# A change to a kernel

A Trainium2 kernel in raw Bass. Each change is traced through the code before it is run; then its result is given, and at the end why.

## The inputs

From the reference program:

~~~python
D_MODEL = 1024
BATCH = 1
SEQ = 256
DEPTH = 2
DEC_BATCH = 8
DEC_SEQ = 1
PAST_LEN = 2048
PAGE_SIZE = 128
HEAD_DIM = 64
D_A = 3 * D_MODEL // 8
D_B = D_MODEL // 4
D_C = D_MODEL - D_A - D_B
N_HEADS_B = D_B // HEAD_DIM
CONV_A = 3
CONV_C = 31
CHUNK = 128
D_IN = 3 * D_A + 2 * D_B + 2 * D_C
D_PLE = 256
D_FF = 11 * D_MODEL // 4
N_EXPERTS = 8
TOP_K = 2
D_EXPERT = 2 * D_MODEL
N_DENSE = (DEPTH + 1) // 2
N_MOE = DEPTH // 2
EPS = 1e-6
kernel_name = 'hybrid_conv_chunkmlp_conformer_decoder_step'
_drawn_inputs = setup_inputs
def setup_inputs(seed: int = 0) -> dict:
    key = jax.random.key(seed)
    ks = iter(jax.random.split(key, 40))
    f32 = jnp.float32
    def nrm(shape, scale):
        return jax.random.normal(next(ks), shape, f32) * scale
    def gain(shape):
        return 1.0 + nrm(shape, 0.05)
    return {
        'x_prompt': nrm((BATCH, SEQ, D_MODEL), 1.0),
        'x_sample': nrm((DEC_BATCH, DEC_SEQ, D_MODEL), 1.0),
        'state_conv_a': nrm((DEPTH, DEC_BATCH, CONV_A - 1, D_A), 1.0),
        'state_conv_c': nrm((DEPTH, DEC_BATCH, CONV_C - 1, D_C), 1.0),
        'p_prompt': nrm((DEPTH, BATCH, SEQ, D_PLE), 1.0),
        'p_sample': nrm((DEPTH, DEC_BATCH, DEC_SEQ, D_PLE), 1.0),
        'g_mix': gain((DEPTH, D_MODEL)),
        'w_in': nrm((DEPTH, D_MODEL, D_IN), D_MODEL ** -0.5),
        'w_conv_a': nrm((DEPTH, CONV_A, D_A), CONV_A ** -0.5),
        'w_s': nrm((DEPTH, N_HEADS_B, CHUNK, CHUNK), CHUNK ** -0.5),
        'b_s': 1.0 + nrm((DEPTH, N_HEADS_B, CHUNK), 0.1),
        'g_ln_b': gain((DEPTH, D_B)),
        'b_ln_b': nrm((DEPTH, D_B), 0.02),
        'w_conv_c': nrm((DEPTH, CONV_C, D_C), CONV_C ** -0.5),
        'b_conv_c': nrm((DEPTH, D_C), 0.02),
        'g_ln_c': gain((DEPTH, D_C)),
        'b_ln_c': nrm((DEPTH, D_C), 0.02),
        'g_out': gain((DEPTH, D_MODEL)),
        'w_o': nrm((DEPTH, D_MODEL, D_MODEL), D_MODEL ** -0.5),
        'g_ffn': gain((DEPTH, D_MODEL)),
        'w_ff_gate': nrm((N_DENSE, D_MODEL, D_FF), D_MODEL ** -0.5),
        'w_ff_up': nrm((N_DENSE, D_MODEL, D_FF), D_MODEL ** -0.5),
        'w_ff_down': nrm((N_DENSE, D_FF, D_MODEL), D_FF ** -0.5),
        'w_router': nrm((N_MOE, D_MODEL, N_EXPERTS), D_MODEL ** -0.5),
        'w_ex_gate': nrm((N_MOE, N_EXPERTS, D_MODEL, D_EXPERT), D_MODEL ** -0.5),
        'w_ex_up': nrm((N_MOE, N_EXPERTS, D_MODEL, D_EXPERT), D_MODEL ** -0.5),
        'w_ex_down': nrm((N_MOE, N_EXPERTS, D_EXPERT, D_MODEL), D_EXPERT ** -0.5),
        'g_ple': gain((DEPTH, D_MODEL)),
        'w_ple_gate': nrm((DEPTH, D_MODEL, D_MODEL), D_MODEL ** -0.5),
        'w_ple_proj': nrm((DEPTH, D_PLE, D_MODEL), D_PLE ** -0.5),
        'g_final': gain((D_MODEL,)),
    }
def setup_inputs(seed=0):
    import zlib
    import numpy as np
    out = dict(_drawn_inputs(seed))
    spreads = {}
    factors = {'b_ln_b': 2.878, 'b_ln_c': 2.879, 'g_ple': 5.619}
    for name, (base, spread) in spreads.items():
        noise = np.random.default_rng([zlib.crc32(name.encode()), seed]).standard_normal(out[name].shape)
        drawn = base * np.exp(spread * noise) if base else spread * noise
        out[name] = __import__('jax').numpy.asarray(drawn.astype(out[name].dtype))
    for name, factor in factors.items():
        out[name] = (out[name] * factor).astype(out[name].dtype)
    return out
~~~

## The kernel

This version passes the check below. Parts that the changes do not touch are left out, as marked.

~~~python
from contextlib import ExitStack
import concourse.bass as bass
from concourse import mybir
F32 = mybir.dt.float32
I32 = mybir.dt.int32
ALU = mybir.AluOpType
ACT = mybir.ActivationFunctionType
AX_X = mybir.AxisListType.X
P = 128
D_MODEL, SEQ, DEPTH, NB = 1024, 256, 2, 8
HEAD = 64
D_A, D_B = 3 * D_MODEL // 8, D_MODEL // 4
D_C = D_MODEL - D_A - D_B
TAPS_A, TAPS_C = 3, 31
D_PLE, D_FF, N_EXP, D_EXP = 256, 11 * D_MODEL // 4, 8, 2 * D_MODEL
EPS = 1e-6
T = SEQ + NB
KD = D_MODEL // P
CA, CB, CC = D_A // P, D_B // P, D_C // P
NHEAD = D_B // HEAD
CHUNKS = SEQ // P
KF, KE, KP = D_FF // P, D_EXP // P, D_PLE // P
TT = CHUNKS + 1
TOKS = [P] * CHUNKS + [NB]
CAP = 96
ROUNDS = -(-T // CAP)
UNITS = ROUNDS * N_EXP
WBLOCKS = 32
RING = 6
PRE_MOE = (2 * (KD * (3 * CA + 2 * CB + 2 * CC) + KP * KD + KD * KD) + 3 * KF * KD + KD * KD) // WBLOCKS
UNIT_SLOTS = 3 * KE * KD // WBLOCKS
GU_SLOTS = 2 * KE * KD // WBLOCKS
TAIL_SLOTS = KD * KD // WBLOCKS
SLOTS = PRE_MOE + N_EXP * UNIT_SLOTS + TAIL_SLOTS
assert UNIT_SLOTS % RING == 0
PAR = {}
_at = 0
for _name, _n in (("g_mix", KD), ("g_ln_b", CB), ("b_ln_b", CB), ("b_conv_c", CC), ("g_ln_c", CC),
                  ("b_ln_c", CC), ("g_out", KD), ("g_ffn", KD), ("g_ple", KD), ("g_final", KD),
                  ("w_conv_a", CA * TAPS_A), ("w_conv_c", CC * TAPS_C), ("b_s", CB * P), ("w00", CB),
                  ("w_sT", NHEAD * P), ("w_router", KD * N_EXP)):
    PAR[_name] = (_at, _n)
    _at += _n
NPAR = _at
NST_A, NST_C = CA * NB * (TAPS_A - 1), CC * NB * (TAPS_C - 1)
N_ZC, N_ZAB = 2 * CC, 3 * CA + 2 * CB
BASE = []
_at = 0
for _l in range(DEPTH):
    _b = {}
    for _name, _n in (("zc", N_ZC), ("zab", N_ZAB), ("pp", KD), ("wo", KD),
                      ("ff", 2 * KF if _l == 0 else 0), ("down", KD if _l == 0 else 0), ("ple", KD)):
        _b[_name] = _at
        _at += _n
    BASE.append(_b)
BANKS = 4
def build(nc, wstream, x_in, p_in, par_in, state_in, y_out, a_prompt, a_sample, c_prompt, c_sample, v_sample):
    with ExitStack() as ctx:
        def sb(name, shape, dt=F32):
            return ctx.enter_context(nc.sbuf_tensor(name, shape, dt))
        def sem(name):
            return ctx.enter_context(nc.semaphore(name))
        ring = sb("ring", [P, RING, WBLOCKS, P])
        h = sb("h", [P, KD, T])
        gh = sb("gh", [P, KD, T])
        sq = sb("sq", [P, KD, T])
# ... lines 67 to 84 left out
        before = sb("before", [P, P])
        ident = sb("ident", [P, P])
        eps = sb("eps", [P, 1])
        iota = sb("iota", [P, CAP])
        lt8 = sb("lt8", [P, N_EXP, N_EXP])
        yn = work[:, 0:KD * T].rearrange("p (c t) -> p c t", t=T)
# ... lines 91 to 95 left out
        _o = TT * D_MODEL
        xg = work[:, _o:_o + KD * CAP].rearrange("p (c t) -> p c t", t=CAP)
        _o += KD * CAP
        hexp = work[:, _o:_o + KE * CAP].rearrange("p (c t) -> p c t", t=CAP)
        cv = sb("cv", [P, CC, T])
        lnb = sb("lnb", [P, CB, T])
        small = sb("small", [P, 2048])
        yT = cv[:, :, :].rearrange("p c t -> p (c t)")[:, 0:KD * CAP].rearrange("p (c t) -> p c t", t=CAP)
        ytok = small[0:CAP, 0:D_MODEL]
        GT = rstd2
        onehot = vtok[:, :, :].rearrange("p j d -> p (j d)")[:, 0:TT * CAP].rearrange("p (j t) -> p j t", t=CAP)
        gated = sb("gated", [P, TT, CAP])
        _s = [D_MODEL]
        def cut(*shape):
            n = 1
            for k in shape:
                n *= k
            v = small[:, _s[0]:_s[0] + n]
            _s[0] += n
            return v if len(shape) == 1 else v.rearrange(
                "p (a b) -> p a b", b=shape[1]) if len(shape) == 2 else v.rearrange(
                "p (a b c) -> p a b c", b=shape[1], c=shape[2])
# ... lines 118 to 125 left out
        top = cut(5, TT)
        place = cut(TT, UNITS + 1)
        member = cut(TT, UNITS + 1)
        weight = cut(TT, UNITS + 1)
        most = cut(1)
        flag = sb("flag", [1, 1], I32)
        assert _s[0] <= 2048
        bank = [ctx.enter_context(nc.psum_tensor(f"bank{i}", [P, 512], F32)) for i in range(8)]
        def col(l, name, i=0):
            o = PAR[name][0] + i
            return par[:, l, o:o + 1]
        def cols(l, name):
            o, n = PAR[name]
            return par[:, l, o:o + n]
        consts = sem("consts_ready")
        loaded = [sem(f"layer_inputs_loaded_{l}") for l in range(DEPTH)]
        x_loaded = sem("x_loaded")
        landed = [sem(f"slot_landed_{i}") for i in range(RING)]
        slots_used = sem("slots_used")
        over_landed = [sem(f"overflow_slot_landed_{i}") for i in range(RING)]
        over_used = sem("overflow_slots_used")
        acc_ready = sem("acc_ready")
        acc_evac = sem("acc_evacuated")
# ... lines 149 to 151 left out
        L = [{n: sem(f"{n}_{l}") for n in (
# ... lines 153 to 156 left out
            "gh_ple", "sq_ple", "ms_ple", "root_ple", "sig_ple", "tails", "w_sT", "y_fin_sq", "y_fin_h")}
            for l in range(DEPTH)]
        F = {n: sem(n) for n in ("ms_fin", "root_fin", "y_fin", "normed", "turned", "ntok", "logits",
                                 "exp_in", "exp_out", "member", "ranks")}
        M = [{n: sem(f"{n}_{k}") for n in (
            "onehot", "gated", "gathered", "xg", "gu_ready", "silu", "gu_free", "gt_turned", "gt", "down",
            "yT", "y_turned", "ytok", "sc_ready", "sc_free")} for k in ("moe", "over")]
        block = ctx.enter_context(nc.Block())
        @block.sync
        def _(sp):
            sp.dma_start(h[:, :, :], x_in).then_inc(x_loaded, 16)
            def layer_inputs(l):
                sp.dma_start(par[:, l, :], par_in[l]).then_inc(loaded[l], 16)
                sp.dma_start(sta[:, l], state_in[l, :, 0:NST_A].rearrange(
                    "p (c b k) -> p c b k", c=CA, b=NB)).then_inc(loaded[l], 16)
                sp.dma_start(stc[:, l], state_in[l, :, NST_A:NST_A + NST_C].rearrange(
                    "p (c b k) -> p c b k", c=CC, b=NB)).then_inc(loaded[l], 16)
                sp.dma_start(pe_in[:, l], p_in[l]).then_inc(loaded[l], 16)
            def load(slot, pos):
                sp.dma_start(ring[:, pos], wstream[slot].rearrange("p (w n) -> p w n", n=P)).then_inc(landed[pos], 16)
            layer_inputs(0)
            for s in range(RING):
                load(s, s)
            layer_inputs(1)
            turns = (PRE_MOE + N_EXP * UNIT_SLOTS) // RING
            with sp.Fori(1, turns) as n:
                for pos in range(RING):
                    sp.wait_ge(slots_used, n * RING + (pos + 1 - RING))
                    sp.dma_start(ring[:, pos], wstream[bass.ds(n * RING + pos, 1)].rearrange(
                        "s p (w n) -> p (s w) n", n=P)).then_inc(landed[pos], 16)
            for s in range(turns * RING, PRE_MOE + N_EXP * UNIT_SLOTS):
                sp.wait_ge(slots_used, s - RING + 1)
                load(s, s % RING)
            sp.wait_ge(flag_ready, 1)
            some = sp.value_load(flag[0:1, 0:1], min_val=0, max_val=1)
            with sp.If(some > 0):
                sp.wait_ge(slots_used, PRE_MOE + N_EXP * UNIT_SLOTS)
                with sp.Fori(0, ROUNDS - 1) as r:
                    with sp.Fori(0, N_EXP) as e:
                        for j in range(UNIT_SLOTS):
                            pos = (PRE_MOE + j) % RING
                            sp.wait_ge(over_used, r * (N_EXP * UNIT_SLOTS) + e * UNIT_SLOTS + (j + 1))
                            sp.dma_start(ring[:, pos], wstream[bass.ds(e * UNIT_SLOTS + (PRE_MOE + j), 1)].rearrange(
                                "s p (w n) -> p (s w) n", n=P)).then_inc(over_landed[pos], 16)
                sp.wait_ge(over_used, (ROUNDS - 1) * N_EXP * UNIT_SLOTS + RING)
            for s in range(SLOTS - TAIL_SLOTS, SLOTS):
                sp.wait_ge(slots_used, s - RING + 1)
                load(s, s % RING)
        @block.gpsimd
        def _(pool):
            for d, t in ones.items():
                pool.memset(t[:, :], 1.0 / d).then_inc(consts, 1)
            pool.memset(eps[:, :], EPS).then_inc(consts, 1)
            pool.memset(ident[:, :], 0.0).then_inc(consts, 1)
            pool.memset(before[:, :], 1.0).then_inc(consts, 1)
            pool.memset(lt8[:, :, :], 1.0).then_inc(consts, 1)
            pool.memset(apad[:, :, 0:TAPS_A - 1], 0.0).then_inc(consts, 1)
            pool.memset(cpad[:, :, 0:TAPS_C - 1], 0.0).then_inc(consts, 1)
            pool.iota(iota[:, :], [[1, CAP]], base=0, channel_multiplier=0,
                      allow_small_or_imprecise_dtypes=True).then_inc(consts, 1)
            n = len(ones) + 7
            pool.wait_ge(consts, n)
            pool.affine_select(out=ident[:, :], in_=ident[:, :], compare_op=ALU.not_equal, fill=1.0,
                               base=0, pattern=[[-1, P]], channel_multiplier=1).then_inc(consts, 1)
            pool.affine_select(out=before[:, :], in_=before[:, :], compare_op=ALU.is_gt, fill=0.0,
                               base=0, pattern=[[1, P]], channel_multiplier=-1).then_inc(consts, 1)
            pool.affine_select(out=lt8[:, :, :], in_=lt8[:, :, :], compare_op=ALU.is_gt, fill=0.0,
                               base=0, pattern=[[1, N_EXP], [-1, N_EXP]], channel_multiplier=0).then_inc(consts, 1)
            for l in range(DEPTH):
                pool.wait_ge(loaded[l], 64)
                v = cols(l, "w_sT").rearrange("p (h t) -> p h t", t=P)
                pool.affine_select(out=v, in_=v, compare_op=ALU.is_ge, fill=0.0, base=0,
                                   pattern=[[0, NHEAD], [1, P]], channel_multiplier=-1).then_inc(L[l]["w_sT"], 1)
            for l in range(DEPTH):
                S = L[l]
                pool.wait_ge(S["glu"], 2 * CC)
                pool.dma_start(c_prompt[l], cpad[:, :, SEQ:SEQ + TAPS_C - 1]).then_inc(stored, 16)
                pool.dma_start(c_sample[l], xc[:, :, :, :]).then_inc(stored, 16)
                pool.wait_ge(S["ln_b"], CB)
                pool.dma_start(v_sample[l], lnb[:, :, SEQ:T]).then_inc(stored, 16)
                pool.wait_ge(S["y_a"], 1)
                pool.dma_start(a_prompt[l], apad[:, :, SEQ:SEQ + TAPS_A - 1]).then_inc(stored, 16)
                pool.dma_start(a_sample[l], xa[:, :, :, :]).then_inc(stored, 16)
                pool.wait_ge(stored, 80 * (l + 1))
                pool.nop().then_inc(S["tails"], 1)
            for c in range(0, KD, 4):
                pool.wait_ge(F["y_fin"], c + 4)
                pool.dma_start(y_out[:, c:c + 4, :], yn[:, c:c + 4, :]).then_inc(stored, 16)
            pool.wait_ge(stored, 16 * (5 * DEPTH + 2))
        def route(pe):
            pe.wait_ge(F["normed"], KD)
            for j in range(TT):
                for half in range(2):
                    b = (2 * j + half) % BANKS
                    if 2 * j + half >= BANKS:
                        pe.wait_ge(F["ntok"], 2 * j + half - BANKS + 1)
                    for c in range(4):
                        k = half * 4 + c
                        mm = pe.transpose(bank[b][0:TOKS[j], c * P:(c + 1) * P], gh[:, k, j * P:j * P + TOKS[j]],
                                          ident[:, :])
                    mm.then_inc(F["turned"], 1)
            wr = cols(1, "w_router").rearrange("p (k e) -> p k e", e=N_EXP)
            for j in range(TT):
                for k in range(KD):
                    mm = pe.matmul(bank[5][0:TOKS[j], j * N_EXP:(j + 1) * N_EXP], gh[:, k, j * P:j * P + TOKS[j]],
                                   wr[:, k, :], start=(k == 0), stop=(k == KD - 1))
            mm.then_inc(F["logits"], 1)
            pe.wait_ge(F["member"], 1)
            for j in range(TT + 1):
                n = TOKS[j] if j < TT else P
                for i in range(min(j, TT - 1) + 1):
                    w = before if i == j else ones[1]
                    mm = pe.matmul(bank[6][0:n, j * N_EXP:(j + 1) * N_EXP], w[0:TOKS[i], 0:n],
                                   member[0:TOKS[i], i, 0:N_EXP], start=(i == 0), stop=(i == min(j, TT - 1)))
            mm.then_inc(F["ranks"], 1)
        def experts(pe, S, units, slot_landed, slot_used, turn, prior):
            def gather():
                for k in range(KD):
                    for j in range(TT):
                        mm = pe.matmul(bank[2 + k // 4][:, (k % 4) * CAP:(k % 4 + 1) * CAP],
                                       ntok[0:TOKS[j], j, k * P:(k + 1) * P], onehot[0:TOKS[j], j, :],
                                       start=(j == 0), stop=(j == TT - 1))
                    if k % 4 == 3:
                        mm.then_inc(S["gathered"], 1)
            def turn_back(u):
                pe.wait_ge(S["yT"], 2 * u + 2)
                for k in range(KD):
                    mm = pe.transpose(bank[2 + k // 4][0:CAP, (k % 4) * P:(k % 4 + 1) * P], yT[:, k, :], ident[:, :])
                    if k % 4 == 3:
                        mm.then_inc(S["y_turned"], 1)
            def add_back(u, ks, last=None):
                for k in ks:
                    if k == 0:
                        pe.wait_ge(S["gt"], u + 1)
                        pe.wait_ge(S["ytok"], 2 * u + 2)
                    pe.wait_ge(S["sc_free"], KD * u + (k + 1))
                    pe.matmul(bank[6 + k % 2][:, 0:T], ytok[:, k * P:(k + 1) * P], GT[0:CAP, :],
                              start=True, stop=True).then_inc(S["sc_ready"], 1)
            pe.wait_ge(S["onehot"], 1)
            gather()
            with pe.Fori(0, units) as u:
                for j in range(UNIT_SLOTS):
                    pos = (PRE_MOE + j) % RING
                    if j < GU_SLOTS:
                        if j == 0:
                            pe.wait_ge(S["xg"], 2 * u + 2)
                        pe.wait_ge(S["gu_free"], GU_SLOTS * u + (j + 1))
                    elif j == GU_SLOTS:
                        pe.wait_ge(S["gu_free"], GU_SLOTS * u + (GU_SLOTS + 2))
                    pe.wait_ge(slot_landed[pos], u * (16 * (UNIT_SLOTS // RING)) + 16 * turn(j))
                    for w in range(WBLOCKS):
                        if j < GU_SLOTS:
                            i, k = divmod(w, KD)
                            mm = pe.matmul(bank[j % 2][:, i * CAP:(i + 1) * CAP], ring[:, pos, w, :], xg[:, k, :],
                                           start=(k == 0), stop=(k == KD - 1))
                        else:
                            d, k = divmod((j - GU_SLOTS) * WBLOCKS + w, KE)
                            mm = pe.matmul(bank[4 + d // 4][:, (d % 4) * CAP:(d % 4 + 1) * CAP], ring[:, pos, w, :],
                                           hexp[:, k, :], start=(k == 0), stop=(k == KE - 1))
                            if k == KE - 1 and d % 4 == 3:
                                mm.then_inc(S["down"], 1)
                        if w == 0:
                            mm.then_inc(slot_used, 1)
                    if j < GU_SLOTS:
                        mm.then_inc(S["gu_ready"], 1)
                    if j == 1:
                        turn_back(u)
                    elif j == 2:
                        add_back(u, range(0, 4))
                    elif j == 3:
                        add_back(u, range(4, 8))
                    elif j == 6:
                        pe.wait_ge(S["sc_free"], KD * u + (KD + 1))
                        for i in range(TT):
                            mm = pe.transpose(bank[6][0:CAP, i * P:i * P + TOKS[i]], gated[0:TOKS[i], i, :],
                                              ident[0:TOKS[i], 0:TOKS[i]])
                        mm.then_inc(S["gt_turned"], 1)
                    elif j == GU_SLOTS - 1:
                        pe.wait_ge(S["onehot"], u + 2)
                        gather()
            turn_back(units)
            add_back(units, range(KD))
        @block.tensor
        def _(pe):
            used = [0]
            def dense_blocks(n_blocks_done, n):
                for b in range(n_blocks_done, n_blocks_done + n):
                    s, w = divmod(b, WBLOCKS)
                    if w == 0:
                        pe.wait_ge(landed[s % RING], 16 * (s // RING + 1))
                    yield ring[:, s % RING, w, :], w == 0 and 0 < s < SLOTS - TAIL_SLOTS
            def project(first_chunk, n_chunks, rhs, k_waits=None):
                for i in range(n_chunks):
                    c = first_chunk + i
                    if c >= BANKS:
                        pe.wait_ge(acc_evac, c - BANKS + 1)
                    for k, (w, tell) in enumerate(dense_blocks(used[0], len(rhs))):
                        if i == 0 and k_waits:
                            pe.wait_ge(*k_waits[k])
                        mm = pe.matmul(bank[c % BANKS][:, 0:T], w, rhs[k], start=(k == 0), stop=(k == len(rhs) - 1))
                        if tell:
                            mm.then_inc(slots_used, 1)
                    mm.then_inc(acc_ready, 1)
                    used[0] += len(rhs)
            def average(out, d, srcs, signal, waits=None):
                for k, s in enumerate(srcs):
                    if waits:
                        pe.wait_ge(waits[0], waits[1] + k)
                    mm = pe.matmul(out[:, 0:T], ones[d][:, :], s, start=(k == 0), stop=(k == len(srcs) - 1))
                mm.then_inc(signal, 1)
            ghs = [gh[:, k, :] for k in range(KD)]
            ghs_mix = [gh_mix[:, k, :] for k in range(KD)]
            pe.wait_ge(consts, len(ones) + 10)
            for l in range(DEPTH):
                S, B = L[l], BASE[l]
                average(bank[4], D_MODEL, [sq[:, k, :] for k in range(KD)], S["ms_mix"], (S["sq_mix"], 1))
                project(B["zc"], N_ZC, ghs_mix, [(S["gh_mix"], k + 1) for k in range(KD)])
                project(B["zab"], 2 * CB, ghs_mix)
                average(bank[5], D_B, [zb[:, c, :] for c in range(CB)], S["mean_b"], (S["gelu"], 1))
                project(B["zab"] + 2 * CB, 2, ghs_mix)
                pe.wait_ge(S["sq_b"], 1)
                average(bank[5], D_B, [sq[:, c, :] for c in range(CB)], S["var_b"])
                project(B["zab"] + 2 * CB + 2, 3 * CA - 2, ghs_mix)
                pe.wait_ge(S["ln_b"], CB)
                for t in range(CHUNKS):
                    for c in range(CB):
                        mm = pe.transpose(bank[5][:, (t * CB + c) * P:(t * CB + c + 1) * P],
                                          lnb[:, c, t * P:(t + 1) * P], ident[:, :])
                mm.then_inc(S["vt"], 1)
                average_c = [cv[:, c, :] for c in range(CC)]
                pe.wait_ge(S["taps"], 1)
                average(bank[4], D_C, average_c, S["mean_c"])
                pe.wait_ge(loaded[l], 64)
                project(B["pp"], 4, [pe_in[:, l, k, :] for k in range(KP)])
                pe.wait_ge(S["vtok"], 1)
                pe.wait_ge(S["w_sT"], 1)
                wsT = cols(l, "w_sT").rearrange("p (h t) -> p h t", t=P)
                for t in range(CHUNKS):
                    for c in range(CB):
                        for j in range(2):
                            mm = pe.matmul(bank[6 + t][:, (c * 2 + j) * P:(c * 2 + j + 1) * P],
                                           vtok[:, t, c * P:(c + 1) * P], wsT[:, 2 * c + j, :], start=True, stop=True)
                mm.then_inc(S["mixed"], 1)
                pe.wait_ge(S["sq_c"], 1)
                average(bank[5], D_C, [sq[:, CB + c, :] for c in range(CC)], S["var_c"])
                project(B["pp"] + 4, KD - 4, [pe_in[:, l, k, :] for k in range(KP)])
                at = 0
                for g, (d, n) in enumerate(((D_A, CA), (D_B, CB), (D_C, CC))):
                    pe.wait_ge(S["ys_sq"], g + 1)
                    average(bank[4 + g], d, [sq[:, at + c, :] for c in range(n)], S["y_ms"])
                    at += n
                project(B["wo"], KD, [yn[:, k, :] for k in range(KD)], [(S["yn"], k + 1) for k in range(KD)])
                average(bank[4], D_MODEL, [sq[:, k, :] for k in range(KD)], S["ms_ffn"], (S["sq_ffn"], 1))
                if l == 0:
                    project(B["ff"], 2 * KF, ghs, [(S["gh_ffn"], k + 1) for k in range(KD)])
                    project(B["down"], KD, [hid[:, k, :] for k in range(KF)], [(S["hid"], k + 1) for k in range(KF)])
                else:
                    route(pe)
                    experts(pe, M[0], N_EXP, landed, slots_used, lambda j: (PRE_MOE + j) // RING + 1, 1)
                    pe.wait_ge(flag_ready, 1)
                    some = pe.value_load(flag[0:1, 0:1], min_val=0, max_val=1)
                    with pe.If(some > 0):
                        experts(pe, M[1], UNITS - N_EXP, over_landed, over_used, lambda j: j // RING + 1, 0)
                    used[0] += N_EXP * UNIT_SLOTS * WBLOCKS
                average(bank[4], D_MODEL, [sq[:, k, :] for k in range(KD)], S["ms_ple"], (S["sq_ple"], 1))
                project(B["ple"], KD, ghs, [(S["gh_ple"], k + 1) for k in range(KD)])
            average(bank[4], D_MODEL, [sq[:, k, :] for k in range(KD)], F["ms_fin"], (L[1]["y_fin_sq"], 1))
        def gu_halves(j):
            return bank[j % 2][:, 0:4 * CAP].rearrange("p (f g t) -> p g f t", g=2, t=CAP)
        sg = sig[:, :, 0:2 * CAP].rearrange("p b (f t) -> p b f t", t=CAP)
        def expert_gates(act, S, units):
            with act.Fori(0, units) as u:
                for j in range(GU_SLOTS):
                    act.wait_ge(S["gu_ready"], GU_SLOTS * u + (j + 1))
                    act.wait_ge(S["gu_free"], GU_SLOTS * u + (j + 1))
                    nc.scalar.activation(sg[:, j % 2], gu_halves(j)[:, 0], ACT.Silu).then_inc(S["silu"], 1)
        @block.scalar
        def _(act):
            def root_of(src, dst, ready, signal):
                act.wait_ge(*ready)
                nc.scalar.activation(dst[:, :], src[:, 0:T], ACT.Sqrt, bias=eps[:, :]).then_inc(signal, 1)
            act.wait_ge(consts, len(ones) + 10)
            act.wait_ge(x_loaded, 16)
            for k in range(KD):
                nc.scalar.activation(sq[:, k, :], h[:, k, :], ACT.Square).then_inc(L[0]["sq_mix"], 1)
            for l in range(DEPTH):
                S, B = L[l], BASE[l]
                root_of(bank[4], root, (S["ms_mix"], 1), S["root_mix"])
                for c in range(CC):
                    act.wait_ge(acc_evac, B["zc"] + 2 * c + 2)
                    nc.scalar.activation(sig[:, c % 2, :], pp[:, 2 * c + 1, :], ACT.Sigmoid).then_inc(S["sigmoid_zc"], 1)
                    if c == 0:
                        continue
                    if c == 1:
                        act.wait_ge(S["glu"], 2)
                for c in range(CB):
                    act.wait_ge(acc_evac, B["zab"] + c + 1)
                    nc.scalar.activation(zb[:, c, :], ycat[:, c, :], ACT.Gelu_apprx_tanh).then_inc(S["gelu"], 1)
                for c in range(CB, 2 * CB):
                    act.wait_ge(acc_evac, B["zab"] + c + 1)
                    nc.scalar.activation(zb[:, c, :], ycat[:, c, :], ACT.Gelu_apprx_tanh).then_inc(S["gelu"], 1)
                act.wait_ge(S["xc_b"], 1)
                nc.scalar.activation(sq[:, 0:CB, :], lnb[:, :, :], ACT.Square).then_inc(S["sq_b"], 1)
                root_of(bank[5], root, (S["var_b"], 1), S["root_b"])
# ... lines 461 to 493 left out
                else:
# ... lines 495 to 499 left out
                    with act.If(some > 0):
                        expert_gates(act, M[1], UNITS - N_EXP)
                    for k in range(KD):
                        act.wait_ge(S["gh_ple"], k + 1)
# ... lines 504 to 516 left out
        def route_tokens(dve, link, S):
# ... lines 518 to 547 left out
            v.tensor_tensor(top[:, 2, :], top[:, 1, :], top[:, 0, :], ALU.subtract).then_inc(F["exp_in"], 1)
            for r in range(ROUNDS + 1):
                n = min(N_EXP, UNITS + 1 - r * N_EXP)
                i = v.tensor_tensor(member[:, :, r * N_EXP:r * N_EXP + n], first[:, :, 0:n], second[:, :, 0:n], ALU.add)
            i.then_inc(F["member"], 1)
# ... lines 553 to 558 left out
            link(v.tensor_tensor(second, second, top[:, 1, :].unsqueeze(2).to_broadcast(full), ALU.mult))
            for r in range(ROUNDS + 1):
                n = min(N_EXP, UNITS + 1 - r * N_EXP)
                i = v.tensor_tensor(weight[:, :, r * N_EXP:r * N_EXP + n], first[:, :, 0:n], second[:, :, 0:n], ALU.add)
            link(i)
            dve.wait_ge(F["ranks"], 1)
            link(v.memset(place, 0.0))
            for r in range(ROUNDS + 1):
                n = min(N_EXP, UNITS + 1 - r * N_EXP)
                for j in range(TT):
                    v.tensor_scalar(place[0:TOKS[j], j, r * N_EXP:r * N_EXP + n],
                                    bank[6][0:TOKS[j], j * N_EXP:j * N_EXP + n], float(r * CAP), None, ALU.subtract)
            link(v.tensor_reduce(most[0:1, :], bank[6][0:1, TT * N_EXP:(TT + 1) * N_EXP], AX_X, ALU.max))
            v.tensor_scalar(flag[0:1, 0:1], most[0:1, :], float(CAP), None, ALU.is_gt).then_inc(flag_ready, 1)
            dve.wait_ge(flag_ready, 1)
        def expert_rows(dve, S, units, first_unit):
            v = nc.vector
            def one_hot(u, what, out):
                for j in range(TT):
                    n = TOKS[j]
                    i = v.tensor_scalar(out[0:n, j, :], iota[0:n, :], place[0:n, j, bass.ds(u, 1)],
                                        what[0:n, j, bass.ds(u, 1)], ALU.is_equal, ALU.mult)
                return i
            def sums(u, ks):
                for k in ks:
                    dve.wait_ge(S["sc_ready"], KD * u + (k + 1))
                    v.tensor_tensor(h[:, k, :], h[:, k, :], bank[6 + k % 2][:, 0:T], ALU.add).then_inc(S["sc_free"], 1)
            def rows_out(u):
                for half in range(2):
                    dve.wait_ge(S["y_turned"], 2 * u + (half + 1))
                    v.tensor_copy(ytok[:, half * 512:(half + 1) * 512], bank[2 + half][0:CAP, :]).then_inc(S["ytok"], 1)
            def rows_in(u):
                for half in range(2):
                    dve.wait_ge(S["gathered"], 2 * u + (half + 1))
                    v.tensor_copy(xg[:, half * 4:half * 4 + 4, :].rearrange("p c t -> p (c t)"),
                                  bank[2 + half][:, 0:4 * CAP]).then_inc(S["xg"], 1)
            for half in range(2):
                v.memset(yT[:, half * 4:half * 4 + 4, :], 0.0).then_inc(S["yT"], 1)
            v.memset(GT[0:CAP, :], 0.0).then_inc(S["gt"], 1)
            one_hot(first_unit, member, onehot).then_inc(S["onehot"], 1)
            dve.wait_ge(S["gt"], 1)
            for i in range(2):
                dve.nop().then_inc(S["gu_free"], 1)
                dve.nop().then_inc(S["sc_free"], 1)
            if first_unit:
                for i in range(RING):
                    dve.nop().then_inc(over_used, 1)
            rows_in(0)
            with dve.Fori(0, units) as u:
                one_hot(u + (first_unit + 1), member, onehot).then_inc(S["onehot"], 1)
                one_hot(u + first_unit, weight, gated).then_inc(S["gated"], 1)
                for j in range(GU_SLOTS):
                    dve.wait_ge(S["silu"], GU_SLOTS * u + (j + 1))
                    v.tensor_tensor(hexp[:, 2 * j:2 * j + 2, :], sg[:, j % 2], gu_halves(j)[:, 1], ALU.mult).then_inc(
                        S["gu_free"], 1)
                    if j == 1:
                        rows_out(u)
                    elif j == 2:
                        sums(u, range(0, 4))
                    elif j == 3:
                        sums(u, range(4, 8))
                    elif j == 6:
                        dve.wait_ge(S["gt_turned"], u + 1)
                        v.tensor_copy(GT[0:CAP, :], bank[6][0:CAP, 0:T]).then_inc(S["gt"], 1)
                rows_in(u + 1)
                for half in range(2):
                    dve.wait_ge(S["down"], 2 * u + (half + 1))
                    v.tensor_copy(yT[:, half * 4:half * 4 + 4, :].rearrange("p c t -> p (c t)"),
                                  bank[4 + half][:, 0:4 * CAP]).then_inc(S["yT"], 1)
            rows_out(units)
            sums(units, range(KD))
        @block.vector
        def _(dve):
            steps = [0]
            def link(ins):
                steps[0] += 1
                ins.then_inc(dve_step, 1)
                dve.wait_ge(dve_step, steps[0])
            def tick(ins):
                steps[0] += 1
                ins.then_inc(dve_step, 1)
                return steps[0]
            def gain(l, name, k, signal, dst=gh):
                nc.vector.tensor_scalar(dst[:, k, :], h[:, k, :], col(l, name, k), None, ALU.mult).then_inc(signal, 1)
            def reciprocal_root(ready, dst=rstd):
                dve.wait_ge(*ready)
                link(nc.vector.reciprocal(dst[:, :], root[:, :]))
            def evacuate(chunk, dst, scale=rstd):
                dve.wait_ge(acc_ready, chunk + 1)
                nc.vector.tensor_tensor(dst, bank[chunk % BANKS][:, 0:T], scale[:, :], ALU.mult).then_inc(acc_evac, 1)
            def add_to_h(chunk, k):
                dve.wait_ge(acc_ready, chunk + 1)
                nc.vector.tensor_tensor(h[:, k, :], h[:, k, :], bank[chunk % BANKS][:, 0:T], ALU.add).then_inc(acc_evac, 1)
                dve.wait_ge(acc_evac, chunk + 1)
            dve.wait_ge(consts, len(ones) + 10)
            dve.wait_ge(x_loaded, 16)
            dve.wait_ge(loaded[0], 64)
            for k in range(KD):
                gain(0, "g_mix", k, L[0]["gh_mix"], gh_mix)
            for l in range(DEPTH):
                S, B = L[l], BASE[l]
                dve.wait_ge(loaded[l], 64)
                if l:
                    dve.wait_ge(L[l - 1]["tails"], 1)
                nc.vector.tensor_copy(xa[:, :, :, 0:TAPS_A - 1], sta[:, l])
                link(nc.vector.tensor_copy(xc[:, :, :, 0:TAPS_C - 1], stc[:, l]))
                reciprocal_root((S["root_mix"], 1))
                wc = cols(l, "w_conv_c").rearrange("p (c k) -> p c k", k=TAPS_C)
                for c in range(CC):
                    evacuate(B["zc"] + 2 * c, pp[:, 2 * c, :])
                    evacuate(B["zc"] + 2 * c + 1, pp[:, 2 * c + 1, :])
                    dve.wait_ge(S["sigmoid_zc"], c + 1)
                    dve.wait_ge(acc_evac, B["zc"] + 2 * c + 1)
# ... lines 672 to 699 left out
                def some_taps(n):
                    for _ in range(n):
                        next(taps, None)
# ... lines 703 to 767 left out
                                                bs[:, c, 0:1], ALU.mult, ALU.add)
                link(i)
                dve.wait_ge(S["gelu"], 2 * CB)
                nc.vector.tensor_tensor(ycat[:, CA:CA + CB, :], ycat[:, CA:CA + CB, :], zb[:, CB:2 * CB, :],
                                        ALU.mult).then_inc(S["y_b"], 1)
                for k in range(4, KD):
                    dve.wait_ge(acc_ready, B["pp"] + k + 1)
                    nc.vector.tensor_copy(pp[:, k, :], bank[(B["pp"] + k) % BANKS][:, 0:T]).then_inc(acc_evac, 1)
                dve.wait_ge(S["y_b"], 1)
                dve.wait_ge(S["y_c"], CC)
                at = 0
                for g, n in enumerate((CA, CB, CC)):
                    reciprocal_root((S["y_root"], g + 1))
                    for c in range(at, at + n):
                        nc.vector.scalar_tensor_tensor(yn[:, c, :], ycat[:, c, :], col(l, "g_out", c), rstd[:, :],
                                                       ALU.mult, ALU.mult).then_inc(S["yn"], 1)
                    at += n
                for k in range(KD):
                    add_to_h(B["wo"] + k, k)
                    gain(l, "g_ffn", k, S["gh_ffn"])
                reciprocal_root((S["root_ffn"], 1))
                if l == 0:
                    for f in range(KF):
                        if f >= 2:
                            dve.wait_ge(S["silu"], f - 1)
                        evacuate(B["ff"] + 2 * f, up[:, f % 2, :])
                        evacuate(B["ff"] + 2 * f + 1, hid[:, f, :])
                        dve.wait_ge(acc_evac, B["ff"] + 2 * f + 2)
                        dve.wait_ge(S["silu"], f + 1)
                        nc.vector.tensor_tensor(hid[:, f, :], hid[:, f, :], sig[:, f % 2, :], ALU.mult).then_inc(
                            S["hid"], 1)
                    for k in range(KD):
                        add_to_h(B["down"] + k, k)
                        gain(l, "g_ple", k, S["gh_ple"])
                else:
                    route_tokens(dve, link, S)
                    expert_rows(dve, M[0], N_EXP, 0)
                    dve.wait_ge(flag_ready, 1)
                    some = dve.value_load(flag[0:1, 0:1], min_val=0, max_val=1)
                    with dve.If(some > 0):
                        expert_rows(dve, M[1], UNITS - N_EXP, N_EXP)
                    dve.wait_ge(M[0]["sc_free"], KD * (N_EXP + 1) + 2)
                    for k in range(KD):
                        gain(l, "g_ple", k, S["gh_ple"])
                reciprocal_root((S["root_ple"], 1))
                for k in range(KD):
                    if k >= 2:
                        dve.wait_ge(S["sig_ple"], k - 1)
                    evacuate(B["ple"] + k, up[:, k % 2, :])
                    dve.wait_ge(S["sig_ple"], k + 1)
                    link(nc.vector.tensor_tensor(pp[:, k, :], pp[:, k, :], sig[:, k % 2, :], ALU.mult))
                    if l + 1 < DEPTH:
                        link(nc.vector.tensor_tensor(h[:, k, :], h[:, k, :], pp[:, k, :], ALU.add))
                        gain(l + 1, "g_mix", k, L[l + 1]["gh_mix"], gh_mix)
                    else:
                        nc.vector.tensor_tensor(h[:, k, :], h[:, k, :], pp[:, k, :], ALU.add).then_inc(S["y_fin_h"], 1)
            reciprocal_root((F["root_fin"], 1))
            dve.wait_ge(L[DEPTH - 1]["y_fin_h"], KD)
            for k in range(KD):
                nc.vector.scalar_tensor_tensor(yn[:, k, :], h[:, k, :], col(0, "g_final", k), rstd[:, :], ALU.mult,
                                               ALU.mult).then_inc(F["y_fin"], 1)
def _blocks(w, order=None):
    import numpy as np
    k, n = w.shape
    b = w.reshape(k // P, P, n // P, P).transpose(2, 0, 1, 3)
    if order is not None:
        b = b[np.asarray(order)]
    return b.reshape(-1, P, P)
def _features(a):
    import numpy as np
    lead = a.shape[:-1]
    b = a.reshape(*lead, a.shape[-1] // P, P)
    return np.moveaxis(np.moveaxis(b, -1, 0), -1, 1)
def kernel(**inputs):
    import numpy as np
    import concourse.bacc as _bacc
    from concourse.bass_utils import run_bass_kernel_spmd as _run
    a = {k: np.asarray(v) for k, v in inputs.items()}
    ca = list(range(CA))
    o_gc, o_xa, o_b, o_c = CA, 2 * CA, 3 * CA, 3 * CA + 2 * CB
    in_order = [o_c + CC * j + c for c in range(CC) for j in range(2)]
    in_order += [o_b + CB + c for c in range(CB)] + [o_b + c for c in range(CB)]
    in_order += [o for c in ca for o in (o_gc + c, o_xa + c)] + ca
    def gate_up(g, u):
        b = np.stack([_blocks(g).reshape(-1, KD, P, P), _blocks(u).reshape(-1, KD, P, P)], axis=1)
        return b.reshape(-1, P, P)
# ... lines 854 to 866 left out
    def tokens(prompt, sample):
        return _features(np.concatenate([prompt.reshape(SEQ, -1), sample.reshape(NB, -1)]))
# ... lines 869 to 894 left out
    aps = [nc.dram_tensor(n, v.shape, F32, kind="ExternalInput").ap() for n, v in arrays.items()]
    aps += [nc.dram_tensor(n, s, F32, kind="ExternalOutput").ap() for n, s in outs.items()]
    build(nc, *aps)
    r = _run(nc, [arrays], core_ids=[0]).results[0]
    def rows(v, lead):
        v = np.moveaxis(np.moveaxis(v, 1, -1), 0, -1)
        return np.ascontiguousarray(v.reshape(*lead, -1))
# ... lines 902 to 908 left out
~~~

## The check

Each version is built for the chip and then run in the instruction-level simulator with its race detector on. The run must end, and the outputs must be finite and agree with the reference within bounds. A version can fail by a data race, a semaphore race, a deadlock, NaN or inf, wrong values, a read of memory that it has not written, or a refusal by the build. The simulator fills memory that was never written with NaN and refuses most reads of bytes that still belong to an earlier tile. The race detector takes semaphore waits and drains, with what follows from them, as order. Queue order serves between TensorE's matmuls and transposes, except in the row-tile case below; on another engine it does not order a compute instruction's write after an earlier compute instruction's read, whatever the distance. It also counts as data races, when nothing orders them, two engines on one PSUM bank and 32-partition quadrant, reads included; two matmuls from different row tiles of one tiling mode into one bank and quadrant; and two Pool instructions in which different Q7 cores both read or both write the same 16 partitions, the cores being counted from each operand's start partition. A wait on an engine's compute instruction covers its earlier compute instructions. Most reads of SBUF or PSUM bytes last written under another tensor's name are refused, padding included.

## Change 1, to the kernel above

~~~diff
--- before.py
+++ after.py
@@ -22,7 +22,7 @@
 KF, KE, KP = D_FF // P, D_EXP // P, D_PLE // P
 TT = CHUNKS + 1
 TOKS = [P] * CHUNKS + [NB]
-CAP = 96
+CAP = 72
 ROUNDS = -(-T // CAP)
 UNITS = ROUNDS * N_EXP
 WBLOCKS = 32
@@ -195,10 +195,10 @@
                     with sp.Fori(0, N_EXP) as e:
                         for j in range(UNIT_SLOTS):
                             pos = (PRE_MOE + j) % RING
-                            sp.wait_ge(over_used, r * (N_EXP * UNIT_SLOTS) + e * UNIT_SLOTS + (j + 1))
+                            sp.wait_ge(over_used, r * (N_EXP * UNIT_SLOTS) + e * UNIT_SLOTS + (j + 2))
                             sp.dma_start(ring[:, pos], wstream[bass.ds(e * UNIT_SLOTS + (PRE_MOE + j), 1)].rearrange(
                                 "s p (w n) -> p (s w) n", n=P)).then_inc(over_landed[pos], 16)
-                sp.wait_ge(over_used, (ROUNDS - 1) * N_EXP * UNIT_SLOTS + RING)
+                sp.wait_ge(over_used, (ROUNDS - 1) * N_EXP * UNIT_SLOTS + RING + 1)
             for s in range(SLOTS - TAIL_SLOTS, SLOTS):
                 sp.wait_ge(slots_used, s - RING + 1)
                 load(s, s % RING)
@@ -269,7 +269,7 @@
                     mm = pe.matmul(bank[6][0:n, j * N_EXP:(j + 1) * N_EXP], w[0:TOKS[i], 0:n],
                                    member[0:TOKS[i], i, 0:N_EXP], start=(i == 0), stop=(i == min(j, TT - 1)))
             mm.then_inc(F["ranks"], 1)
-        def experts(pe, S, units, slot_landed, slot_used, turn, prior):
+        def experts(pe, S, units, slot_landed, slot_used, turn):
             def gather():
                 for k in range(KD):
                     for j in range(TT):
@@ -278,10 +278,12 @@
                                        start=(j == 0), stop=(j == TT - 1))
                     if k % 4 == 3:
                         mm.then_inc(S["gathered"], 1)
-            def turn_back(u):
+            def turn_back(u, tell=False):
                 pe.wait_ge(S["yT"], 2 * u + 2)
                 for k in range(KD):
                     mm = pe.transpose(bank[2 + k // 4][0:CAP, (k % 4) * P:(k % 4 + 1) * P], yT[:, k, :], ident[:, :])
+                    if k == 0 and tell:
+                        mm.then_inc(slot_used, 1)
                     if k % 4 == 3:
                         mm.then_inc(S["y_turned"], 1)
             def add_back(u, ks, last=None):
@@ -334,7 +336,7 @@
                     elif j == GU_SLOTS - 1:
                         pe.wait_ge(S["onehot"], u + 2)
                         gather()
-            turn_back(units)
+            turn_back(units, tell=True)
             add_back(units, range(KD))
         @block.tensor
         def _(pe):
@@ -412,11 +414,11 @@
                     project(B["down"], KD, [hid[:, k, :] for k in range(KF)], [(S["hid"], k + 1) for k in range(KF)])
                 else:
                     route(pe)
-                    experts(pe, M[0], N_EXP, landed, slots_used, lambda j: (PRE_MOE + j) // RING + 1, 1)
+                    experts(pe, M[0], N_EXP, landed, slots_used, lambda j: (PRE_MOE + j) // RING + 1)
                     pe.wait_ge(flag_ready, 1)
                     some = pe.value_load(flag[0:1, 0:1], min_val=0, max_val=1)
                     with pe.If(some > 0):
-                        experts(pe, M[1], UNITS - N_EXP, over_landed, over_used, lambda j: j // RING + 1, 0)
+                        experts(pe, M[1], UNITS - N_EXP, over_landed, over_used, lambda j: j // RING + 1)
                     used[0] += N_EXP * UNIT_SLOTS * WBLOCKS
                 average(bank[4], D_MODEL, [sq[:, k, :] for k in range(KD)], S["ms_ple"], (S["sq_ple"], 1))
                 project(B["ple"], KD, ghs, [(S["gh_ple"], k + 1) for k in range(KD)])
@@ -627,6 +629,7 @@
                                   bank[4 + half][:, 0:4 * CAP]).then_inc(S["yT"], 1)
             rows_out(units)
             sums(units, range(KD))
+            dve.wait_ge(S["sc_free"], KD * (units + 1) + 2)
         @block.vector
         def _(dve):
             steps = [0]
@@ -806,7 +809,6 @@
                     some = dve.value_load(flag[0:1, 0:1], min_val=0, max_val=1)
                     with dve.If(some > 0):
                         expert_rows(dve, M[1], UNITS - N_EXP, N_EXP)
-                    dve.wait_ge(M[0]["sc_free"], KD * (N_EXP + 1) + 2)
                     for k in range(KD):
                         gain(l, "g_ple", k, S["gh_ple"])
                 reciprocal_root((S["root_ple"], 1))
~~~

### Trace

1. The diff, hunk by hunk.
 - `CAP` 96→72. This resizes `xg`, `hexp`, `yT`, `ytok`, `onehot`, `gated`, `iota`, `sg` and `gu_halves`. `ROUNDS`=ceil(264/72)=4 (was 3), `UNITS`=32 (was 24), and `place`, `member`, `weight` become TT×33.
 - The SP overflow loads wait on `over_used` at `j + 2`; the closing wait becomes `RING + 1`.
 - `experts` loses the argument `prior`.
 - `turn_back` gains `tell`, one increment of `slot_used` on its first transpose; the final call sets it.
 - Both calls of `experts` drop the last argument.
 - `expert_rows` ends with a wait on its own `sc_free`; the wait after the If goes.

2. Shapes. D_C=384, so CC=3 and `cv` has 792 elements; `yT` takes 8·72=576. `onehot` takes 216 of `vtok`. `gu_halves` takes 288 columns of one bank, as (f=2, g=2, t=72), matching `i` 0..3 at `i * CAP`. `xg` and `hexp` shrink inside `work`. The cuts in `small` grow by 3·3·8=72 elements. The last cuts total 15+297+1=313 after 1024, leaving 711 for the cuts whose lines are left out, so that sum cannot be formed.

3. PE operands at 72. The `yT` transpose gives [72,128] in `bank[2 + k // 4][0:CAP, ...]`; the reader `bank[2 + half][0:CAP, :]` takes the same 72 rows and all 512 columns. The gated transposes fill rows 0:72, columns 0..263 of bank 6, and `GT` copies exactly these. `add_back` contracts `ytok[0:72]` with `GT[0:CAP, :]`, both from partition 0. The Trainium skill's PSUM page says a write sets bits across its whole quadrant, so partitions 72..95 get bits too. Nobody reads them, and matmuls into them begin with `start`.

4. Indices. Round loops run r=0..4, with n=8,8,8,8,1. The highest prefetch in M[1] is u=23: 23+8+1=32, inside 33; `weight` reaches 31. At r=4 the place is rank−288, with ranks at most 263, so no match. Four rounds hold 288 ≥ 264 tokens.

5. Is the overflow now taken? 264 tokens with two experts each make 528 assignments, 66 per expert on average; more than 72 for some expert is likely. The overflow must therefore be traced as live.

6. Can SP enter it? `sp.wait_ge(slots_used, PRE_MOE + N_EXP * UNIT_SLOTS)`: PRE_MOE=1056/32=33, UNIT_SLOTS=12, so 129. Dense slots 1..32 tell: 32. M[0] tells 8·12=96: 128. Without more this would hang. The new `tell` on `turn_back(8)` makes 129. That transpose waits `yT` ≥ 18; DVE gives 2+16=18. Reached. It also follows all ring matmuls of M[0] on TensorE, so every ring position is free.

7. Do earlier loads suffer from the extra count? The highest ordinary wait is for tail slot 130: 125. The extra increment comes after 128. Harmless.

8. Overflow loads. Let G be the overflow slot. Reuse of slot G−6 needs slot G−5's first matmul, hence G−4 PE increments, plus 6 DVE nops: G+2, which is `j + 2`.
 - G=0..4 wait 2..6, met by the nops.
 - G=5 waits 7, met by slot 0's first matmul, whose load is already issued.
 - Middle, G=100: 102 = 6+96, so slot 95's first matmul, after slot 94's reads.
 - Last, G=287: 289 = 6+283, slot 282's first matmul.
 - Closing wait: 3·96+7=295; supply 6+288+1=295. It is met by the tell and protects the tail loads from the overflow slots' reads.

9. Can PE and nop increments of `over_used` trade places? PE's first one follows `S["xg"]` ≥ 2, whose copies come after the six nops on DVE. The sets are ordered, so no wait is ambiguous.

10. Landing counts: pos=(33+j)%6. j=0 and j=6 share pos 3; PE waits 32u+16 and 32u+32. Each position has one load in flight, because the next waits for use of the former. Last: 32·23+32=768 equals 48 loads' share, 48·16. Tail slots use `landed`, separate: slot 129, pos 3, 16·22.

11. The boundary between M[0] and M[1] on DVE. Supply of `sc_free`: 2+8·9=74, the value awaited at the end; for M[1] 2+8·25=202, awaited 202.
 - `h`: M[1]'s first sum and the later `gain` read sums that DVE itself wrote; each waits on the right set. The removed wait covered M[0] only, and this one replaces it in both branches.
 - `xg`: `rows_in(8)` wrote it; `rows_in(0)` of M[1] rewrites it. The wait at 74 covers the earlier instruction.
 - `yT` memset: readers `turn_back(8)` closed by `y_turned` 18.
 - `GT` memset and `ytok`: readers closed by `sc_ready` 72.
 - `onehot`: reader gather closed by `gathered` 18. `gated`: by `gt_turned` 8.

12. Banks in M[1]. The first gather writes banks 2 and 3 after `onehot` ≥ 1, which follows `rows_out(8)` on DVE. At j=0 banks 0 and 1 follow `xg`, after all earlier multiplies; those followed ACT's `silu`. Banks 4 and 5 at j=8 need `gu_free` 8u+10, after the previous `yT` copies. Bank 6 at j=6 needs `sc_free` 8u+9: nops 2, sum index 8u+6 done, the last on bank 6. That same wait orders PE after `gated`, written earlier in the iteration.

13. Per unit inside M[1]: the gather at j=7 rewrites banks 2 and 3; `add_back` at j=2 already waited `ytok` 2u+2, hence `rows_out(u)`. The final PLE matmuls wait on `gh_ple` or on its squares, after every M[1] read. Does ACT overwrite `sg` early? `gu_free` 8u+j+1 means the multiply two before is done; at M[1]'s start the wait at 74 precedes the nops. Closed. ACT's own load of `some` is in left-out lines.

14. Weighing: the riskiest new activity is the overflow's ring reuse and its entry, closed by `mm.then_inc(slot_used, 1)` with counts 129 and 295, and by the `sc_free` wait at 74 and 202. The unseen cuts of `small` are the residual doubt. The forecast is that the version passes.

Verdict before the run: it passes the check (chance of passing: 86 in 100).

### Result

The version passed the check.

## Why change 1 passed

A near version failed with a data race:

~~~text
RaceCondition: Single-core race (core 0)
READ(h) without proper synchronization with prior op WRITE(h) which is DVE instruction #1565, but this READ is only synchronized with DVE instructions through #1564.
Prior Instruction I-5148 : DVE TensorTensor wait:S[sc_ready_over]>=199 out=[dt.float32@h_set+1584:[[2112, 128], [1, 264]]] in=[dt.float32@h_set+1584:[[2112, 128], [1, 264]], dt.float32@bank6_set:[[512, 128], [1, 264]]] op=AluOpType.add  update:S[sc_free_over]++1
[cut]
~~~

From that version to this one:

~~~diff
--- before.py
+++ after.py
@@ -630,4 +630,5 @@
             rows_out(units)
             sums(units, range(KD))
+            dve.wait_ge(S["sc_free"], KD * (units + 1) + 2)
         @block.vector
         def _(dve):
@@ -809,5 +810,4 @@
                     with dve.If(some > 0):
                         expert_rows(dve, M[1], UNITS - N_EXP, N_EXP)
-                    dve.wait_ge(M[0]["sc_free"], KD * (N_EXP + 1) + 2)
                     for k in range(KD):
                         gain(l, "g_ple", k, S["gh_ple"])
~~~

The weakest place is the exit from the overflow. After `with dve.If(some > 0)`, `gain(l, "g_ple", k, ...)` reads the `h` that the last `sums(units, range(KD))` wrote. Both are DVE instructions. The VectorE page of the Trainium skill says that the DRAIN does not make a same-engine read-after-write safe, and the check takes waits and drains as order.

In the near version the only wait there was on `M[0]["sc_free"]`, ≥ 74, which says nothing of `M[1]`. Its message names the write: `sc_ready_over` ≥ 199 = 8·24+7, so u=24, k=6, at `h_set+1584` = 6·264. PE's `add_back` for k=7 waits `sc_free` ≥ 200, that is 2 nops and 198 sums, through k=5. DVE therefore learns of k=5 (likely #1564), and k=6 (#1565) stays open. The reader is cut; it is likely the `gain` for k=6.

`dve.wait_ge(S["sc_free"], KD * (units + 1) + 2)` now waits for 74 in `M[0]` and 202 in `M[1]`, every sum included. At `CAP = 96` the old wait was enough if the overflow branch was not taken, which is likely: that version passes the check, and without `tell` the printed code gives SP's entry wait of 129 only 32+96=128 increments.

SP's entry at 129 is met by 32+96+1, the last from `tell`; its closing wait 295 by 6+288+1.

On a chip. No chip run of this version is shown, and a pass in the simulator leaves that open.

The trace in hindsight. The forecast was right. Step 11 decided it: it counted 74 and 202 and saw that the removed wait "covered M[0] only". Steps 6 and 8 closed the other real risks, the entry count 129 and the ring reuse at G+2; both recount correctly. The near version's message confirms the likelihood of step 5 for this input, since a semaphore of the overflow set had reached its last unit. Step 2 left the sum of `small` open and step 13 the lines around ACT's load of `some`, both resting on left-out lines; the pass settles these for the build and the simulator.

To carry over. When a change makes a second conditional pass over the same buffer live, check that the wait after it counts that pass's own semaphore to its last write, and that every entry and closing count has a matching supply of increments.
